# A change to a kernel

A Trainium2 kernel in raw Bass for eight cores. Each change is traced through the code before it is run; then its result is given, and at the end why.

## The inputs

From the reference program:

~~~python
D_MODEL = 1024
BATCH = 8
SEQ = 4096
DEPTH = 1
MLA_HEADS = 8
MLA_NOPE_DIM = 64
MLA_ROPE_DIM = 32
MLA_V_DIM = 64
MLA_Q_RANK = 384
MLA_KV_RANK = 256
MLA_QK_DIM = MLA_NOPE_DIM + MLA_ROPE_DIM
RET_HEADS = 4
RET_QK_DIM = 64
RET_V_DIM = 128
CHUNK = 128
Q_BLOCK = 128
MLA_WIDTH = MLA_HEADS * MLA_V_DIM
RET_WIDTH = RET_HEADS * RET_V_DIM
D_MIX = MLA_WIDTH + RET_WIDTH
IN_SPLITS = (MLA_Q_RANK, MLA_KV_RANK, MLA_ROPE_DIM,
             RET_HEADS * RET_QK_DIM, RET_HEADS * RET_QK_DIM, RET_WIDTH, RET_WIDTH)
IN_COLS = sum(IN_SPLITS)
D_FF = ((8 * D_MODEL + 3 * 256 - 1) // (3 * 256)) * 256
ROPE_BASE = 10000.0
EPS = 1e-6
kernel_name = "hybrid_mla_retention_sandwich_adaln"
def setup_inputs(seed: int = 0) -> dict:
    key = jax.random.key(seed)
    ks = jax.random.split(key, 24)
    L = DEPTH
    nrm = lambda k, shape, fan_in: jax.random.normal(k, shape, jnp.float32) * fan_in ** -0.5
    gain = lambda k, n: 1.0 + 0.05 * jax.random.normal(k, (L, n), jnp.float32)
    return {
        "x": jax.random.normal(ks[0], (BATCH, SEQ, D_MODEL), jnp.float32),
        "c": jax.random.normal(ks[1], (BATCH, D_MODEL), jnp.float32),
        "positions": (jax.random.randint(ks[2], (BATCH, 1), 0, 512, jnp.int32)
                      + jnp.arange(SEQ, dtype=jnp.int32)[None, :]),
        "w_ada": 0.5 * nrm(ks[3], (L, D_MODEL, 6 * D_MODEL), D_MODEL),
        "b_ada": 0.01 * jax.random.normal(ks[4], (L, 6 * D_MODEL), jnp.float32),
        "pre_norm_mix": gain(ks[5], D_MODEL),
        "w_in": nrm(ks[6], (L, D_MODEL, IN_COLS), D_MODEL),
        "q_a_norm": gain(ks[7], MLA_Q_RANK),
        "w_q_b": nrm(ks[8], (L, MLA_Q_RANK, MLA_HEADS * MLA_QK_DIM), MLA_Q_RANK),
        "kv_a_norm": gain(ks[9], MLA_KV_RANK),
        "w_kv_b": nrm(ks[10], (L, MLA_KV_RANK, MLA_HEADS * (MLA_NOPE_DIM + MLA_V_DIM)), MLA_KV_RANK),
        "mla_out_norm": gain(ks[11], MLA_WIDTH),
        "ret_gn_gain": gain(ks[12], RET_WIDTH),
        "w_out": nrm(ks[13], (L, D_MIX, D_MODEL), D_MIX),
        "post_norm_mix": gain(ks[14], D_MODEL),
        "pre_norm_ffn": gain(ks[15], D_MODEL),
        "w_gate": nrm(ks[16], (L, D_MODEL, D_FF), D_MODEL),
        "w_up": nrm(ks[17], (L, D_MODEL, D_FF), D_MODEL),
        "w_down": nrm(ks[18], (L, D_FF, D_MODEL), D_FF),
        "post_norm_ffn": gain(ks[19], D_MODEL),
    }
~~~

## The kernel

This version passes the check below. Parts that the changes do not touch are left out, as marked.

~~~python
import contextlib
import numpy as np
import concourse.bass as bass
import concourse.mybir as mybir
from concourse.bass_utils import run_bass_kernel_spmd
F32 = mybir.dt.float32
BF16 = mybir.dt.bfloat16
I32 = mybir.dt.int32
AF = mybir.ActivationFunctionType
ALU = mybir.AluOpType
T = 4096
D = 1024
NSB = 8
NTB = 32
DFF = 2816
NJ = 22
NZ = 2208
EPS = 1e-6
PI = float(np.pi)
TURN = 6.283185
SCALE = float(96 ** -0.5)
BASE = 16512
MAGIC = 12582912.0
GROUPS = [(0, 384), (384, 288), (672, 512), (1184, 512), (1696, 512)]
FCUTS = [(i * 512, 512) for i in range(5)] + [(2560, 256)]
ORDER = [7, 6, 5, 4, 3, 2, 1, 0]
ADA_AT = {5: 6, 8: 7, 11: 8, 14: 9, 16: 4, 18: 5, 20: 10, 22: 11}
def bcast(v, dims):
    return bass.AP(v.tensor, v.offset, [list(v.ap[0])] + [list(d) for d in dims])
def sm(m, name, i=None):
    a, n = {"gpre1": (0, 8), "gpre2": (8, 8), "qg": (16, 3), "kvg": (19, 2), "og": (21, 8), "bada": (29, 48), "dec": (77, 2), "epw": (79, 4)}[name]
    return m.smallc[:, a:a + n] if i is None else m.smallc[:, a + i:a + i + 1]
SHARED = {
# ... lines 34 to 39 left out
HOME = {n: k for k, v in SHARED.items() for n in v}
class Sig:
    def __init__(self, sem, name, known):
        self.sem, self.name, self.known = sem, name, known
        self.n = 0
        self.counts = {}
    def up(self, name, key, by):
        self.n += by
        assert (name, key) not in self.counts, (name, key)
        self.counts[name, key] = self.n
        return self.sem, by
class Port:
    def __init__(self, sig, name):
        self.sig, self.name = sig, name
    def up(self, key, by=1):
        return self.sig.up(self.name, key, by)
    def at(self, key):
        return self.sig.sem, 1 if self.sig.known is None else self.sig.known[self.name, key]
class Sigs:
    def __init__(self, nc, ctx, counts):
        self.nc, self.ctx, self.known = nc, ctx, counts
        self.sigs = {}
    def __getitem__(self, name):
        home = HOME.get(name, name)
        if home not in self.sigs:
            self.sigs[home] = Sig(self.ctx.enter_context(self.nc.semaphore(home)), home, None if self.known is None else self.known[home])
        return Port(self.sigs[home], name)
    def counts(self):
        return {k: s.counts for k, s in self.sigs.items()}
class Eng:
    def __init__(self, e):
        self.e = e
        self.passed = {}
    def wait_ge(self, sem, n):
        if self.passed.get(sem.name, 0) < n:
            self.passed[sem.name] = n
            self.e.wait_ge(sem, n)
    def matmul(self, out, lhsT, rhs, start, stop, **kw):
        return self.e.matmul(out, lhsT=lhsT, rhs=rhs, start=start, stop=stop, **kw)
    def transpose(self, out, in_, identity):
        return self.e.transpose(out=out, in_=in_, identity=identity)
    def act(self, out, in_, func, **kw):
        return self.e.activation(out=out, in_=in_, func=func, **kw)
    def tt(self, out, a, b, op):
        return self.e.tensor_tensor(out=out, in0=a, in1=b, op=op)
    def ts(self, out, a, s1, op0, s2=None, op1=None):
        if s2 is None:
            return self.e.tensor_scalar(out=out, in0=a, scalar1=s1, scalar2=None, op0=op0)
        return self.e.tensor_scalar(out=out, in0=a, scalar1=s1, scalar2=s2, op0=op0, op1=op1)
    def stt(self, out, a, s, b, op0, op1):
        return self.e.scalar_tensor_tensor(out=out, in0=a, scalar=s, in1=b, op0=op0, op1=op1)
    def cp(self, out, in_):
        return self.e.tensor_copy(out=out, in_=in_)
    def memset(self, ap, v):
        return self.e.memset(ap, v)
    def bn_stats(self, out, in_):
        return self.e.bn_stats(out=out, in_=in_)
    def bn_aggr(self, out, in_):
        return self.e.bn_aggr(out=out, in_=in_)
    def reciprocal(self, out, in_):
        return self.e.reciprocal(out=out, in_=in_)
    def dma(self, out, in_):
        return self.e.dma_start(out=out, in_=in_)
    def dmat(self, out, in_):
        return self.e.dma_start_transpose(out=out, in_=in_)
class Mem:
    def __init__(self, nc, psum):
        self.nc = nc
        self.n = 0
        self.PP = psum
        self.PS = [p[:, i * 512:(i + 1) * 512] for p in psum for i in range(2)]
        self.PB = [p.bitcast(BF16) for p in self.PS]
        K = 1024
        sb = self.sb
        self.at = 0
        c = self.small
        self.identb = c("identb", 128, BF16)
        self.trib = c("trib", 128, BF16)
        self.smallc = c("smallc", 83, F32)
        self.scb = c("scb", 8, BF16)
        self.cT, self.a1, self.sh1, self.a2, self.sh2, self.ogh = (c(n, 8, F32) for n in ("cT", "a1", "sh1", "a2", "sh2", "ogh"))
        self.mhalf, self.wk = (c(n, 4, F32) for n in ("mhalf", "wk"))
        self.quart = c("quart", 1, F32)
        self.invr = c("invr", 1, F32)
        self.xst = [c("xst", 2, F32) for i in range(2)]
        self.lst = [c("lst", 4, F32) for i in range(2)]
        self.ba = [c("ba", 8, F32) for i in range(2)]
        self.gs = [c("gs", 8, F32) for i in range(2)]
        self.yss, self.yrs = (c(n, 4, F32) for n in ("yss", "yrs"))
        self.rc = [c("rc", 4, F32) for i in range(2)]
        self.bag = [c("bag", 4, F32) for i in range(2)]
        self.st3 = [c("st3", 4, F32) for i in range(2)]
        self.xst2 = [c("xst2", 2, F32) for i in range(2)]
        assert self.at <= 2048, self.at
        self.Dm = sb("Dm", 2048, 512, F32)
        self.G1b = sb("G1b", 4096, D, F32)
        KB, VB, E, Z = 8 * K, 72 * K, 105 * K, 120 * K
        self.KT = [sb("KT", KB + t * 8 * K, 4096, BF16) for t in range(NSB)]
        self.V = [sb("V", VB + t * 4224, 2112, BF16) for t in range(NSB)]
        off = KB
        self.W1 = []
        for a, n in GROUPS:
            self.W1.append(sb("W1", off, 8 * n, BF16))
            off += 16 * n
        off = KB + 35 * K + 512
        self.hT = [sb("hT", off + i * 8 * K, 4096, BF16) for i in range(2)]
        self.wab = self.hT
        self.St = sb("St", off + 16 * K, 32 * 96, F32)
        self.waf = [sb("waf", VB + i * 16 * K, 4096, F32) for i in range(3)]
        self.wadab = sb("wadab", E, 4096, BF16)
        self.bb = sb("bb", E + 8 * K, 512, F32)
        self.gp = sb("gp", E + 10 * K, 512, F32)
        self.cqT = [sb("cqT", Z + i * 3 * K, 1536, BF16) for i in range(2)]
        self.ckT = [sb("ckT", Z + 6 * K + i * 2 * K, 1024, BF16) for i in range(2)]
        self.kpT = [sb("kpT", Z + 10 * K + i * K, 512, BF16) for i in range(2)]
        self.fC = sb("fC", Z + 12 * K, 512, F32)
        self.fS = sb("fS", Z + 14 * K, 512, F32)
        self.fN = sb("fN", Z + 16 * K, 512, F32)
        self.x = [sb("xt", Z + 18 * K + i * 4 * K, D, F32) for i in range(4)]
        self.xn = [sb("xn", Z + 34 * K + i * 2 * K, D, BF16) for i in range(6)]
        self.Ct = sb("Ct", Z + 46 * K, 32 * 48, F32)
        R = Z + 52 * K
        self.turn = sb("turn", R, 1536, F32)
        self.whole = sb("whole", R + 6 * K, 1536, F32)
        self.size = sb("size", R + 12 * K, 1536, F32)
        self.posr = sb("posr", R + 18 * K, 512, I32)
        self.posrf = sb("posrf", R + 20 * K, 512, F32)
        self.fturn = sb("fturn", R + 22 * K, 512, F32)
        self.fwhole = sb("fwhole", R + 24 * K, 512, F32)
        self.fsize = sb("fsize", R + 26 * K, 512, F32)
        self.posk = sb("posk", R + 28 * K + 256, 32, I32)
        self.posf = sb("posf", R + 28 * K + 512, 32, F32)
        self.invt = sb("invt", R + 28 * K, 48, F32)
        self.identf = sb("identf", R + 29 * K, 128, F32)
        self.trif = sb("trif", R + 29 * K + 512, 128, F32)
        self.r1 = sb("r1", R, 512, F32)
        self.r2 = sb("r2", R + 2 * K, 512, F32)
        X = VB + 24 * K
        def ring(m, name, at, ex, cols, dt, size):
            return [sb(name, at + i * size if i < m else ex + (i - m) * size, cols, dt) for i in range(4)]
        self.rqk = ring(3, "rqk", R + 4 * K, X, 512, BF16, K)
        self.sg = ring(3, "sg", R + 11 * K, X + K, 512, F32, 2 * K)
        self.cqn = ring(2, "cqn", R + 33 * K, X + 3 * K, 384, BF16, 768)
        self.ckn = ring(1, "ckn", R + 35 * K + 256, X + 3 * K + 1536, 256, BF16, 512)
        self.kpn = ring(2, "kpn", off + 28 * K + 256, X + 6 * K, 32, BF16, 64)
        self.rv = [sb("rv", R + 7 * K + i * K, 512, BF16) for i in range(4)]
        self.scm = sb("scm", R + 19 * K, 512, BF16)
        self.bd = [sb("bd", R + 20 * K + i * K, 512, BF16) for i in range(3)]
        self.rkT = [sb("rkT", R + 23 * K + i * 512, 256, BF16) for i in range(3)]
        self.Sf = sb("Sf", R + 25 * K, 256, F32)
        self.Sbf = [sb("Sbf", R + 26 * K + i * 512, 256, BF16) for i in range(2)]
# ... lines 191 to 216 left out
        self.ynb = [self.ynb2 + [y.bitcast(BF16)[:, i * 512:(i + 1) * 512] for i in range(2)] for y in self.Y]
        self.yT = [sb("yT", VB + 7 * 4224 + i * 2 * K, 1024, BF16) for i in range(2)]
        self.xt3 = [sb("xt3", KB + 56 * K + i * 4 * K, D, F32) for i in range(2)]
        self.bst = [sb("bst", R + 34 * K + i * 64, 12, F32) for i in range(2)]
        self.ybs = sb("ybs", R + 34 * K + 128, 24, F32)
        self.yba = sb("yba", R + 34 * K + 256, 8, F32)
        v = [VB + i * 4224 for i in range(8)]
        k = [KB + i * 8 * K for i in range(8)]
        self.Wg = [sb("Wg", o, 4096 if i < 5 else 2048, BF16) for i, o in enumerate((k[6], k[4], k[2], Z + 34 * K, Z + 18 * K, E + 8 * K))]
        self.Wu = [sb("Wu", o, 4096 if i < 5 else 2048, BF16) for i, o in enumerate((k[5], k[3], k[1], E, k[0], v[2]))]
# ... lines 227 to 235 left out
    def small(self, name, cols, dt):
        self.at += 32 * (-(-cols * (2 if dt == BF16 else 4) // 32))
        return self.sb(name, self.at - 32 * (-(-cols * (2 if dt == BF16 else 4) // 32)), cols, dt)
    def sb(self, name, off, cols, dt):
        self.n += 1
        assert off + cols * (2 if dt == BF16 else 4) <= 212800, (name, off)
        return self.nc.alloc_sbuf_tensor_at(f"{name}_{self.n}", [128, cols], dt, offset=BASE + off)[:, :]
    def rg(self, lst, m, tb):
        return lst[tb] if tb < 4 else lst[tb % m]
# ... lines 245 to 270 left out
    def __init__(self, banks, free):
        self.banks, self.free, self.n = banks, free, 0
    def take(self, sig, key):
        b = self.banks[self.n % len(self.banks)]
        self.n += 1
        was = []
        for x in b if isinstance(b, tuple) else (b,):
            if x in self.free:
                was.append(self.free[x])
            self.free[x] = sig, key
        return b, was
class Take:
    def __init__(self, sig, key):
        self.sig, self.key = sig, key
def short(si):
    return si >= 5
def copied(si):
    return not short(si + 1)
def qn_sig(s, pair):
    return "qn_act" if (s, pair) == (7, 0) or short(ORDER.index(s) - 1) and s < 7 else "qn"
def kg_sig(pair, t):
    return "kg_act" if pair == 0 and t % 2 == 0 else "kg_dve"
def yT_sig(si):
    return "yT_act" if short(si + 1) and si < 7 else "yT"
def score_items():
    out = []
    for si, s in enumerate(ORDER):
        for h in range(8):
            k = 4 * s
            if short(si):
                it = [((0, kb, 0),) for kb in range(k + 1)] + [((0, k + 1, 128), (384, k + 3, 384)), ((0, k + 2, 256),)]
            else:
                it = [((0, kb, 0), (512, kb + 1, 0)) for kb in range(0, k, 2)]
                it += [((0, k, 0), (512, k + 1, 128)), ((0, k + 2, 256), (256, k + 3, 384))]
            out += [(si, h, parts, n == 0, n == len(it) - 1) for n, parts in enumerate(it)]
    return out
ITEMS = score_items()
LAST = [max(i for i, x in enumerate(ITEMS) if x[0] == si) for si in range(NSB)]
LAG = 3
def cost(u):
    return {"kg": 512, "qn": 512, "qpe": 512, "oproj": 512, "opre": 1024}.get(u[0], 0)
def pieces(u, n, take):
    return [u + (c, n, take if c == 0 else None) for c in range(n)]
def outproj(si):
    def half(j, hf):
        t = Take("mixc" if copied(si) else "mix", (si, j, hf))
        return pieces(("oproj", si, j, hf), 8, t)
# ... lines 318 to 331 left out
def q_steps(s):
    n = [pieces(("qn", s, pair), 3, Take(qn_sig(s, pair), (s, pair))) for pair in range(4)]
    r = [pieces(("qpe", s, q4, sw), 3, Take("qt", (s, q4, sw))) for q4 in range(2) for sw in range(2)]
    return r[0] + r[1] + n[0] + n[1] + r[2] + r[3] + n[2] + n[3] + ([("ql", s - 1)] if s else [])
def weave(units, other):
    q = iter(other)
    out = []
    for u in units:
        out.append(u if u else next(q, None))
    return [u for u in out if u] + list(q)
# ... lines 342 to 349 left out
    def place(u):
        if u[0] == "opre":
            u = u[:-1] + (fr.take(u[-1].sig, u[-1].key),)
        elif isinstance(u[-1], Take):
            u = u[:-1] + (fr.take(u[-1].sig, u[-1].key),)
            held[u[:-3]] = u[-1][0]
        elif u[-1] is None:
            u = u[:-1] + ((held[u[:-3]], []),)
        if u[0] == "ofin":
            u += tuple(held["oproj", u[1], u[2], hf] for hf in range(2))
        p.append(u)
    def kg(pair, t):
        return pieces(("kg", pair, t), 2, Take(kg_sig(pair, t), (t, pair)))
# ... lines 363 to 446 left out
FLOADS = {1: [("u", 3), ("g", 5)], 2: [("g", 0)], 3: [("u", 0)], 4: [("g", 1)], 5: [("u", 1)], 6: [("g", 2), ("u", 5)], 7: [("u", 2), ("g", 4)]}
DLOADS = {8: 0, 10: 1, 12: 3, 14: 4, 17: 5}
LATE = {6: [("g", 3)]}
def p_banks(plan):
    z = [(s[1], s[2]) for s in plan if s[0] == "z"]
    return {k: i % 4 for i, k in enumerate(z)}, {k: z[i - 4] if i >= 4 else None for i, k in enumerate(z)}
def pe_project(pe, m, G, plan):
    PS, PB = m.PS, m.PB
# ... lines 455 to 461 left out
    for ch in range(4):
        wab = m.wab[ch % 2]
        for e in ("dve", "act", "pool"):
            pe.wait_ge(*G["wab_" + e].at(ch))
        for q in range(4):
            for k in range(8):
                x = pe.matmul(PS[7][:, ch * 4 + q:ch * 4 + q + 1], wab[:, k * 512 + q * 128:k * 512 + (q + 1) * 128], m.scb[:, k:k + 1], k == 0, k == 7)
        x.then_inc(*G["ada_full"].up(ch))
    pe_steps(pe, m, G, plan)
def pe_steps(pe, m, G, plan, banks=p_banks(p_plan())):
    PS, PB = m.PS, m.PB
    zb, zprev = banks
    for kind, *a in plan:
        if kind == "z":
            t, g = a
            sb, j = t // 4, t % 4
            hT = m.hT[sb % 2]
            n = GROUPS[g][1]
            if sb == 0:
                pe.wait_ge(*G["hT0_act"].at(0))
# ... lines 482 to 570 left out
def pe_attend(pe, m, G, plan):
    PS, PB = m.PS, m.PB
    def free(was):
        for name, key in was:
            pe.wait_ge(*G[name].at(key))
    for kind, *a in plan:
# ... lines 577 to 591 left out
        elif kind in ("qn", "qpe"):
# ... lines 593 to 605 left out
        elif kind == "S":
# ... lines 607 to 612 left out
            Q = m.Q[si % 2]
# ... lines 614 to 643 left out
        elif kind == "oproj":
            si, j, hf, c, n, (bk, was) = a
            free(was)
            pe.wait_ge(*G[yT_sig(si)].at((si, j)))
            pe.wait_ge(*G["wo"].at(15))
            x = pe.matmul(PS[bk], m.yT[j % 2][:, c * 128:(c + 1) * 128], m.Wo[c][:, hf * 512:(hf + 1) * 512], c == 0, c == 7)
            if c == 7:
                x.then_inc(*G["mix_full"].up((si, j, hf)))
        elif kind == "gu":
            n, jj, *bks = a
            g_, q = jj // 4, jj % 4
            w = 4 if g_ < 5 else 2
            h2T = m.h2T[n % 2]
            pe.wait_ge(*G["fh"].at((n, 7)))
            pe.wait_ge(*G[f"wgu{g_}_in"].at(("g" if g_ == 3 else "u", g_)))
            for nm, W, (bk, was) in (("g", m.Wg, bks[0]), ("u", m.Wu, bks[1])):
                free(was)
                for c in range(8):
                    x = pe.matmul(PS[bk], W[g_][:, c * w * 128 + q * 128:c * w * 128 + (q + 1) * 128], bcast(h2T[:, c * 128:c * 128 + 1], [[D, 4], [1, 128]]), c == 0, c == 7)
                x.then_inc(*G["gate" if nm == "g" else "up"].up((n, jj)))
        elif kind == "dn":
            n, j, *bks = a
            pe.wait_ge(*G["h1"].at((n, NJ - 1)))
            for hf, (bk, was) in enumerate(bks):
                free(was)
                for q in range(NJ):
                    pe.wait_ge(*G[f"wd{q // 8}_in"].at(("d", q // 8 * 2 + 1)))
                    x = pe.matmul(PS[bk], m.h1T[q][:, j * 128:(j + 1) * 128], m.Wd[q // 4][:, q % 4 * D + hf * 512:q % 4 * D + (hf + 1) * 512], q == 0, q == NJ - 1)
                x.then_inc(*G["down"].up((n, j, hf)))
def act_project(act, m, G, plan):
    PS, PB = m.PS, m.PB
    act.wait_ge(*G["small_in"].at("all"))
    act.act(m.scb, m.cT, AF.Silu).then_inc(*G["scb"].up(0))
    act_x(act, m, G, "xq", 0)
    act_x(act, m, G, "xq", 1)
    act_x(act, m, G, "xs", 0)
    act_x(act, m, G, "xq", 2)
    act_x(act, m, G, "xs", 1)
    act_x(act, m, G, "xq", 3)
    act_x(act, m, G, "xs", 2)
    act_x(act, m, G, "xs", 3)
    for ch in range(4):
        act.wait_ge(*G[f"ada_in{ch % 3}"].at(ch))
        if ch > 1:
            act.wait_ge(*G["ada_full"].at(ch - 2))
        act.act(m.wab[ch % 2][:, 1024:2048], m.waf[ch % 3][:, 1024:2048], AF.Copy).then_inc(*G["wab_act"].up(ch))
        if ch == 1:
            act.wait_ge(*G["turn"].at(0))
            act.act(m.size, m.turn, AF.Abs).then_inc(*G["size"].up(0))
            act.wait_ge(*G["turn"].at(1))
            act.act(m.fsize, m.fturn, AF.Abs).then_inc(*G["size"].up(1))
            act.wait_ge(*G["size"].at(1))
            act.act(m.Ct, m.size, AF.Sin, scale=-TURN, bias=m.quart)
            S4 = m.St.rearrange("p (t f) -> p t f", t=32)
            s3 = m.turn.rearrange("p (t f) -> p t f", t=32)
            act.act(S4[:, :, 0:32], s3[:, :, 0:32], AF.Sin, scale=-TURN)
            act.act(S4[:, :, 32:64], s3[:, :, 0:32], AF.Sin, scale=TURN)
            act.act(S4[:, :, 64:80], s3[:, :, 32:48], AF.Sin, scale=-TURN)
            act.act(S4[:, :, 80:96], s3[:, :, 32:48], AF.Sin, scale=TURN)
            act.act(m.fC, m.fsize, AF.Sin, scale=-TURN, bias=m.quart)
            act.act(m.fS, m.fturn, AF.Sin, scale=TURN)
            act.act(m.fN, m.fturn, AF.Sin, scale=-TURN).then_inc(*G["tables"].up(0))
    act.wait_ge(*G["a1"].at(0))
    for j in range(4):
        act.wait_ge(*G["xT_full"].at(j))
    for c in (2, 3, 6, 7):
        x = act.act(bcast(m.hT[0][:, c * 128:c * 128 + 1], [[D, 4], [1, 128]]), PB[c // 2][:, c % 2 * 512:c % 2 * 512 + 512].rearrange("p (j n) -> p j n", j=4),
                    AF.Identity, scale=m.a1[:, c:c + 1], bias=m.sh1[:, c:c + 1])
    x.then_inc(*G["hT0_act"].up(0))
    act_steps(act, m, G, plan)
def act_x(act, m, G, kind, t):
    xt, xn, st = m.x[t % 4], m.xn[t % 6], m.xst[t % 2]
    if kind == "xq":
        act.wait_ge(*G[f"x_in{t % 4}"].at(t))
        if t > 5:
            act.wait_ge(*(G["xT_full"].at(t - 6) if t < 10 else G[f"hT_in{(t - 6) // 4 % 2}"].at((t - 6) // 4 * 4 + 3)))
        if t > 1:
            act.wait_ge(*G["xn"].at(t - 2))
        act.act(xn, xt, AF.Square, scale=1.0 / 32.0, accum_out=st[:, 0:1]).then_inc(*G["xq"].up(t))
    else:
        act.wait_ge(*G["xr"].at(t))
        act.act(xn, xt, AF.Copy, scale=st[:, 1:2]).then_inc(*G["xn"].up(t))
def act_steps(act, m, G, plan, banks=p_banks(p_plan())):
    PS, PB = m.PS, m.PB
    zb = banks[0]
    for kind, *a in plan:
        if kind in ("xq", "xs"):
            act_x(act, m, G, kind, a[0])
# ... lines 732 to 749 left out
        elif kind == "n":
            t, = a
            act.wait_ge(*G["lr"].at(t))
            if t > 3:
                act.wait_ge(*G["lat_b"].at(t - 1))
            act.act(m.rg(m.cqn, 2, t), PS[zb[t, 0]][:, 0:384], AF.Copy, scale=m.lst[t % 2][:, 2:3]).then_inc(*G["cqn"].up(t))
        elif kind == "lat":
            t, = a
            sb, j = t // 4, t % 4
            act.wait_ge(*G["lat_a"].at(t))
            if t > 2:
                act.wait_ge(*G["sc_full"].at(t - 3))
            act.act(m.rkT[t % 3], PB[4][:, 0:256], AF.Copy)
            if sb > 1:
                act.wait_ge(*G[f"lat_out{sb % 2}"].at(sb - 2))
            act.act(m.ckT[sb % 2].rearrange("p (c n) -> p c n", c=2)[:, :, j * 128:(j + 1) * 128], PB[4][:, 256:512].rearrange("p (c n) -> p c n", c=2),
                    AF.Copy).then_inc(*G["lat_act"].up(t))
        elif kind == "v":
            t, = a
            j = t % 4
            act.wait_ge(*G["v_full"].at(t))
            act.act(bcast(m.V[t // 4][:, j * 528:j * 528 + 1], [[66, 8], [1, 64]]), PS[6].rearrange("p (h v) -> p h v", h=8),
                    AF.Copy).then_inc(*G["v_act"].up(t))
        elif kind == "yn":
            t, = a
# ... lines 775 to 781 left out
def act_attend(act, m, G, plan):
    PS = m.PS
    for kind, *a in plan:
        if kind in ("lat", "v", "yn"):
            act_steps(act, m, G, [(kind, *a)])
        elif kind == "kg" and kg_sig(a[0], a[1]) == "kg_act" and a[2] == 1:
            pair, t, c, n, (bk, was) = a
            act.wait_ge(*G["kg_full"].at((t, pair)))
            for e in range(2):
                h = pair * 2 + e
                x = act.act(m.KT[t][0:64, h * 512:(h + 1) * 512], PS[bk][e * 64:(e + 1) * 64, :], AF.Copy)
            x.then_inc(*G["kg_act"].up((t, pair)))
        elif kind == "qn" and qn_sig(a[0], a[1]) == "qn_act" and a[2] == 2:
# ... lines 795 to 798 left out
            for e in range(2):
                h = pair * 2 + e
                x = act.act(m.Q[ORDER.index(s) % 2][0:64, h * 512:(h + 1) * 512], PS[bk][e * 64:(e + 1) * 64, :], AF.Copy)
            x.then_inc(*G["qn_act"].up((s, pair)))
        elif kind == "E":
# ... lines 804 to 811 left out
            elif i == 4:
                act.wait_ge(*G["ro_full"].at(31))
                act.wait_ge(*G["u_full"].at(31))
            act.act(m.PT[i % 6][:, 0:n], m.PP[bks[0] // 2][:, bks[0] % 2 * 512:bks[0] % 2 * 512 + n], AF.Exp, scale=SCALE).then_inc(*G["e"].up(i))
        elif kind == "opre" and yT_sig(a[0]) == "yT_act":
            si, j, (bk, was) = a
            act.wait_ge(*G["yT_full"].at((si, j)))
            act.wait_ge(*G["mix_full"].at((si, j - 2, 1) if j > 1 else (si - 1, j + 2, 1)))
            act.act(m.yT[j % 2], m.PB[bk][:, 0:1024], AF.Copy).then_inc(*G["yT_act"].up((si, j)))
        elif kind == "fq":
            n, j = a
            i = n * 4 + j
            act.wait_ge(*G["xa_in"].at(i))
            if i > 1:
                act.wait_ge(*G[f"h2_in{i % 2}"].at(i - 2))
            act.act(m.xn2[i % 2], m.xa, AF.Square, scale=1.0 / 32.0, accum_out=m.xst2[i % 2][:, 0:1]).then_inc(*G["fq"].up(i))
        elif kind == "gu":
            n, jj, (gb, _), _ = a
            act.wait_ge(*G["gate"].at((n, jj)))
            i = n * NJ + jj
            if i > 1:
                act.wait_ge(*G["h1"].at(((i - 2) // NJ, (i - 2) % NJ)))
            act.act(m.sgt[i % 2], PS[gb], AF.Silu).then_inc(*G["sgt"].up((n, jj)))
        elif kind == "dn":
            n, j, *bks = a
            st = m.st3[j % 2]
            for hf, (bk, _) in enumerate(bks):
                act.wait_ge(*G["down"].at((n, j, hf)))
                if n or j:
                    act.wait_ge(*G["oadd"].at((n, j - 1, 1) if j else (n - 1, 3, 1)))
                act.act(m.t4[:, hf * 512:(hf + 1) * 512], PS[bk], AF.Square, scale=1.0 / 32.0, accum_out=st[:, hf:hf + 1]).then_inc(*G["dsq"].up((n, j, hf)))
def dve_project(dve, m, G, plan):
    PS, PB = m.PS, m.PB
    dve.wait_ge(*G["ident_in"].at(0))
    dve.cp(m.identb, m.identf).then_inc(*G["consts_dve"].up("identb"))
    dve.memset(m.mhalf, -0.5)
    dve.memset(m.quart, PI / 2).then_inc(*G["consts_dve"].up("scalars"))
    dve.wait_ge(*G["pos_in"].at("all"))
    dve.cp(m.trib, m.trif)
    dve.cp(m.posf, m.posk)
    dve.cp(m.posrf, m.posr).then_inc(*G["pos"].up(0))
    for ch in range(4):
        dve.wait_ge(*G[f"ada_in{ch % 3}"].at(ch))
        if ch > 1:
            dve.wait_ge(*G["ada_full"].at(ch - 2))
        dve.cp(m.wab[ch % 2][:, 0:1024], m.waf[ch % 3][:, 0:1024])
        dve.cp(m.wab[ch % 2][:, 2048:3072], m.waf[ch % 3][:, 2048:3072]).then_inc(*G["wab_dve"].up(ch))
        if ch == 0:
            dve.wait_ge(*G["pos"].at(0))
            dve.tt(m.turn.rearrange("p (t f) -> p t f", t=32), bcast(m.posf, [[1, 32], [0, 48]]), bcast(m.invt, [[0, 32], [1, 48]]), ALU.mult).then_inc(*G["ang"].up(0))
            dve.ts(m.fturn, m.posrf, m.invr, ALU.mult).then_inc(*G["ang"].up(1))
            dve.wait_ge(*G["ang"].at(0))
            dve.ts(m.whole, m.turn, MAGIC, ALU.add, -MAGIC, ALU.add).then_inc(*G["ang"].up(2))
            dve.wait_ge(*G["ang"].at(1))
            dve.ts(m.fwhole, m.fturn, MAGIC, ALU.add, -MAGIC, ALU.add).then_inc(*G["ang"].up(3))
            dve.wait_ge(*G["ang"].at(2))
            dve.tt(m.turn, m.turn, m.whole, ALU.subtract).then_inc(*G["turn"].up(0))
            dve.wait_ge(*G["ang"].at(3))
            dve.tt(m.fturn, m.fturn, m.fwhole, ALU.subtract).then_inc(*G["turn"].up(1))
    dve.wait_ge(*G["ada_full"].at(3))
    dve.tt(m.sh1, PS[7][:, 0:8], sm(m, "bada")[:, 0:8], ALU.add)
    dve.tt(m.a1, PS[7][:, 8:16], sm(m, "bada")[:, 8:16], ALU.add).then_inc(*G["a1_sum"].up(0))
    dve.wait_ge(*G["a1_sum"].at(0))
    dve.stt(m.a1, m.a1, 1.0, sm(m, "gpre1"), ALU.add, ALU.mult).then_inc(*G["a1"].up(0))
    dve.wait_ge(*G["a1"].at(0))
    dve.wait_ge(*G["xT_full"].at(3))
    for c in (0, 1, 4, 5):
        x = dve.ts(bcast(m.hT[0][:, c * 128:c * 128 + 1], [[D, 4], [1, 128]]), PB[c // 2][:, c % 2 * 512:c % 2 * 512 + 512].rearrange("p (j n) -> p j n", j=4),
                   m.a1[:, c:c + 1], ALU.mult, m.sh1[:, c:c + 1], ALU.add)
    x.then_inc(*G["hT0_dve"].up(0))
    dve.wait_ge(*G["tables"].at(0))
    dve.memset(m.Sf, 0.0).then_inc(*G["sf0"].up(0))
    dve_steps(dve, m, G, plan)
def dve_steps(dve, m, G, plan, banks=p_banks(p_plan())):
    PS, PB = m.PS, m.PB
    zb = banks[0]
    for kind, *a in plan:
        if kind == "z":
            t, g = a
            Z = PS[zb[t, g]]
            if g == 1:
                dve.wait_ge(*G["sq"].at((t, 1)))
                dve.wait_ge(*G["tables"].at(0))
                if t > 0:
                    dve.wait_ge(*G["kpn"].at(t - 1))
                zk = Z[:, 256:288]
                dve.tt(m.kp1.rearrange("p (a f) -> p a f", a=2), zk.rearrange("p (a f) -> p a f", a=2),
                       bcast(m.Ct[:, t * 48 + 32:t * 48 + 33], [[0, 2], [1, 16]]), ALU.mult)
                dve.tt(m.kp2.rearrange("p (a f) -> p a f", a=2), bass.AP(zk.tensor, zk.offset + 16, [list(zk.ap[0]), [-16, 2], [1, 16]]),
# ... lines 901 to 936 left out
        elif kind == "lat":
# ... lines 938 to 946 left out
            for e in range(2):
                dve.cp(b4[e * 64:(e + 1) * 64, :, e * 128:(e + 1) * 128], p4[e * 64:(e + 1) * 64])
            if sb > 1:
                dve.wait_ge(*G[f"lat_out{sb % 2}"].at(sb - 2))
            dve.cp(m.cqT[sb % 2].rearrange("p (c n) -> p c n", c=3)[:, :, j * 128:(j + 1) * 128], PB[5][:, 256:640].rearrange("p (c n) -> p c n", c=3))
            dve.cp(m.kpT[sb % 2][0:32, j * 128:(j + 1) * 128], PB[5][0:32, 640:768]).then_inc(*G["lat_dve"].up(t))
        elif kind == "ra":
            t, = a
# ... lines 955 to 997 left out
def dve_attend(dve, m, G, plan):
    PS, PB = m.PS, m.PB
    for kind, *a in plan:
        if kind in ("lat", "v", "ra", "rb", "gs", "ada"):
            dve_steps(dve, m, G, [(kind, *a)])
        elif kind == "kg" and kg_sig(a[0], a[1]) == "kg_dve" and a[2] == 1:
            pair, t, c, n, (bk, was) = a
            dve.wait_ge(*G["kg_full"].at((t, pair)))
            for e in range(2):
                h = pair * 2 + e
                x = dve.cp(m.KT[t][0:64, h * 512:(h + 1) * 512], PS[bk][e * 64:(e + 1) * 64, :])
            x.then_inc(*G["kg_dve"].up((t, pair)))
        elif kind == "qpe" and a[3] == 2:
# ... lines 1011 to 1018 left out
        elif kind == "qn" and qn_sig(a[0], a[1]) == "qn" and a[2] == 2:
# ... lines 1020 to 1023 left out
            for e in range(2):
                h = pair * 2 + e
                x = dve.cp(m.Q[ORDER.index(s) % 2][0:64, h * 512:(h + 1) * 512], PS[bk][e * 64:(e + 1) * 64, :])
            x.then_inc(*G["qn"].up((s, pair)))
        elif kind == "PV" and ITEMS[a[0]][4]:
# ... lines 1029 to 1045 left out
        elif kind == "ystat":
            si, = a
            Y = m.Y[si % 2]
# ... lines 1049 to 1074 left out
        elif kind == "opre" and yT_sig(a[0]) == "yT":
# ... lines 1076 to 1079 left out
            elif si == 0:
                dve.wait_ge(*G["pv"].at(LAST[0]))
            dve.cp(m.yT[j % 2], PB[bk][:, 0:1024]).then_inc(*G["yT"].up((si, j)))
        elif kind == "oproj" and a[3] == 7:
            si, j, hf, c, n, (bk, was) = a
# ... lines 1085 to 1088 left out
            if copied(si):
                if j or si:
                    dve.wait_ge(*G["x1a"].at((si, j - 1, hf) if j else (si - 1, 3, hf)))
                else:
                    dve.wait_ge(*G["wo"].at(15))
                dve.cp(m.mixt[hf], PS[bk]).then_inc(*G["mixc"].up((si, j, hf)))
                dve.wait_ge(*G["mixc"].at((si, j, hf)))
            dve.bn_stats(bst[:, hf * 6:(hf + 1) * 6], m.mixt[hf] if copied(si) else PS[bk]).then_inc(*G["bst"].up((si, j, hf)))
# ... lines 1097 to 1109 left out
            n, j = a
            i = n * 4 + j
            dve.wait_ge(*G["fr"].at(i))
            dve.ts(m.xn2[i % 2], m.xa, m.xst2[i % 2][:, 1:2], ALU.mult).then_inc(*G["xn2"].up(i))
        elif kind == "fh":
            n, c = a
            h2T = m.h2T[n % 2]
            for j in range(4):
                dve.wait_ge(*G[f"h2_in{j % 2}"].at(n * 4 + j))
            v = bcast(h2T[:, c * 128:c * 128 + 1], [[D, 4], [1, 128]])
            dve.ts(v, v, m.a2[:, c:c + 1], ALU.mult, m.sh2[:, c:c + 1], ALU.add).then_inc(*G["fh"].up((n, c)))
        elif kind == "gu":
            n, jj, _, (ub, _) = a
            dve.wait_ge(*G["sgt"].at((n, jj)))
            dve.wait_ge(*G["up"].at((n, jj)))
            if n > 0:
                dve.wait_ge(*G["down"].at((n - 1, 3, 1)))
            dve.tt(m.h1T[jj], PS[ub], m.sgt[(n * NJ + jj) % 2], ALU.mult).then_inc(*G["h1"].up((n, jj)))
        elif kind == "dn":
            n, j, *bks = a
            dve.wait_ge(*G["dr"].at((n, j)))
            dve.wait_ge(*G["g2b_in"].at(0))
            for hf, (bk, _) in enumerate(bks):
                hs = slice(hf * 512, (hf + 1) * 512)
                dve.stt(m.t4[:, hs], PS[bk], m.st3[j % 2][:, 2:3], m.G2b[:, hs], ALU.mult, ALU.mult).then_inc(*G["dt"].up((n, j, hf)))
def pool_project(pool, m, G, dr, plan):
    def rstd(o, i, n, sig, key):
        pool.ts(o, i, EPS, ALU.add, 1.0, ALU.mult).then_inc(*G[sig + "_eps"].up(key))
        pool.wait_ge(*G[sig + "_eps"].at(key))
        pool.tt(o, o, m.mhalf[:, 0:n], ALU.pow).then_inc(*G[sig].up(key))
    def x_rstd(t):
        pool.wait_ge(*G["xq"].at(t))
        rstd(m.xst[t % 2][:, 1:2], m.xst[t % 2][:, 0:1], 1, "xr", t)
    def w1_load(g):
        a, n = GROUPS[g]
        for hf in range(2):
            pool.dma(m.W1[g][:, hf * 4 * n:(hf + 1) * 4 * n], bass.AP(dr["w1"].tensor, a * D + hf * 512 * n, [[4 * n, 128], [1, 4 * n]])).then_inc(
                *G[f"w1_in{g}"].up(g if hf else (g, "half"), 16))
    pool.wait_ge(*G["consts_dve"].at("scalars"))
    for t in range(4):
        x_rstd(t)
    for ch in range(4):
        pool.wait_ge(*G[f"ada_in{ch % 3}"].at(ch))
        if ch > 1:
            pool.wait_ge(*G["ada_full"].at(ch - 2))
        pool.cp(m.wab[ch % 2][:, 3072:4096], m.waf[ch % 3][:, 3072:4096]).then_inc(*G["wab_pool"].up(ch))
        if ch == 0:
            w1_load(0)
            w1_load(1)
        elif ch == 1:
            w1_load(2)
        elif ch == 2:
            w1_load(3)
            w1_load(4)
    pool.wait_ge(*G["tables"].at(0))
    for b in m.bd:
        pool.memset(b, 0.0)
    pool.memset(m.Sbf[0], 0.0).then_inc(*G["consts_pool"].up("bd"))
    pool.wait_ge(*G["consts_pool"].at("bd"))
    pool.wait_ge(*G["wk_in"].at("all"))
    for c in range(2):
        x = pool.ts(m.Wv[:, c * 512:(c + 1) * 512], m.Wvf[:, c * 512:(c + 1) * 512], sm(m, "kvg", c), ALU.mult, 0.0, ALU.add)
    x.then_inc(*G["wv"].up(0))
    pool.ts(m.ogh[:, 0:4], sm(m, "og")[:, 0:4], 1.0, ALU.mult, 0.0, ALU.add)
    pool.ts(m.ogh[:, 4:8], sm(m, "og")[:, 4:8], 0.5, ALU.mult, 0.0, ALU.add).then_inc(*G["consts_pool"].up("S"))
    pool_steps(pool, m, G, dr, plan)
def pool_steps(pool, m, G, dr, plan):
    def rstd(o, i, n, sig, key):
        pool.ts(o, i, EPS, ALU.add, 1.0, ALU.mult).then_inc(*G[sig + "_eps"].up(key))
        pool.wait_ge(*G[sig + "_eps"].at(key))
        pool.tt(o, o, m.mhalf[:, 0:n], ALU.pow).then_inc(*G[sig].up(key))
    for kind, *a in plan:
        if kind == "xq":
            t, = a
            pool.wait_ge(*G["xq"].at(t))
            rstd(m.xst[t % 2][:, 1:2], m.xst[t % 2][:, 0:1], 1, "xr", t)
        elif kind == "z" and a[1] == 1:
            t = a[0]
            lst = m.lst[t % 2]
            pool.wait_ge(*G["sq"].at((t, 1)))
            if t > 1:
                pool.wait_ge(*G["cqn"].at(t - 2))
            rstd(lst[:, 2:4], lst[:, 0:2], 2, "lr", t)
            pool.wait_ge(*G["kp"].at(t))
            if t > 3:
                pool.wait_ge(*G["lat_b"].at(t - 2))
            pool.tt(m.rg(m.kpn, 2, t), m.kp1, m.kp2, ALU.add).then_inc(*G["kpn"].up(t))
        elif kind == "z" and a[1] == 2:
            t = a[0]
            pool.wait_ge(*G["rr"].at(t))
            if t > 3:
                pool.wait_ge(*G["u_full"].at(t - 3))
            pool.tt(m.rg(m.rqk, 3, t), m.r1, m.r2, ALU.add).then_inc(*G["rqk"].up(t))
        elif kind == "ra":
            t, = a
            pool.wait_ge(*G["sf"].at(t))
            if t > 0:
                pool.wait_ge(*G["ro_full"].at(t - 1))
            pool.cp(m.Sbf[(t + 1) % 2], m.Sf).then_inc(*G["sbf"].up(t))
        elif kind == "rb":
            t, = a
# ... lines 1211 to 1226 left out
        elif kind == "n" and a[0] + 1 in ADA_AT:
            ch = ADA_AT[a[0] + 1]
            pool.wait_ge(*G["ada_full"].at(([3] + list(ADA_AT.values()))[list(ADA_AT.values()).index(ch)]))
            pool.dma(m.wadab, dr["w_ada"][ch]).then_inc(*G["wadab_in"].up(ch, 16))
        elif kind == "bws":
            i, = a
# ... lines 1233 to 1304 left out
                pool.wait_ge(*G["qp"].at((0, 1)))
                pool.wait_ge(*G["qn_full"].at((0, 3)))
                pool.wait_ge(*G["qp_out1"].at(0))
            elif (w, g) in (("d", 0), ("d", 1)):
                pool.wait_ge(*G["mix_full"].at((7, 3, 1)))
            elif (w, g) == ("d", 3):
                pool.wait_ge(*G["yT_full"].at((7, 3)))
            elif (w, g) == ("d", 4):
                pool.wait_ge(*G["x1_out0"].at((7, 2)))
                pool.wait_ge(*G["x1_out1"].at((7, 3)))
            else:
                pool.wait_ge(*G["pv"].at(LAST[{("g", 0): 1, ("u", 0): 2, ("g", 1): 3, ("u", 1): 4, ("g", 2): 5, ("u", 5): 5, ("u", 2): 6, ("g", 4): 6, ("u", 4): 7, ("d", 2): 7}[w, g]]))
            n = 4 if g < 5 else 2
            dst = {"g": m.Wg, "u": m.Wu, "d": m.Wd}[w][g]
            pool.dma(dst, bass.AP(dr["w" + w].tensor, g * 512 * D, [[n * D, 128], [1, n * D]])).then_inc(*G[f"wd{g // 2}_in" if w == "d" else f"wgu{g}_in"].up((w, g), 16))
        elif kind == "fq":
            n, j = a
            i = n * 4 + j
            st = m.xst2[i % 2]
            pool.wait_ge(*G["fq"].at(i))
            pool.ts(st[:, 1:2], st[:, 0:1], EPS, ALU.add, 1.0, ALU.mult).then_inc(*G["fr_eps"].up(i))
            pool.wait_ge(*G["fr_eps"].at(i))
            pool.tt(st[:, 1:2], st[:, 1:2], m.mhalf[:, 0:1], ALU.pow).then_inc(*G["fr"].up(i))
        elif kind == "dn":
            n, j, *_ = a
            st = m.st3[j % 2]
            pool.wait_ge(*G["dsq"].at((n, j, 1)))
            pool.tt(st[:, 2:3], st[:, 0:1], st[:, 1:2], ALU.add).then_inc(*G["dr_sum"].up((n, j)))
            pool.wait_ge(*G["dr_sum"].at((n, j)))
            pool.ts(st[:, 2:3], st[:, 2:3], EPS, ALU.add, 1.0, ALU.mult).then_inc(*G["dr_eps"].up((n, j)))
            pool.wait_ge(*G["dr_eps"].at((n, j)))
            pool.tt(st[:, 2:3], st[:, 2:3], m.mhalf[:, 0:1], ALU.pow).then_inc(*G["dr"].up((n, j)))
            xb = m.xb[j % 2]
            pool.wait_ge(*G[f"xb_in{j % 2}"].at((n, j)))
            for hf in range(2):
                hs = slice(hf * 512, (hf + 1) * 512)
                pool.wait_ge(*G["dt"].at((n, j, hf)))
                pool.tt(xb[:, hs], xb[:, hs], m.t4[:, hs], ALU.add).then_inc(*G["oadd"].up((n, j, hf)))
def sp_project(sp, m, G, dr, plan):
    def load_x(t):
        sp.dma(m.x[t % 4], dr["x"][t * 128:(t + 1) * 128, :]).then_inc(*G[f"x_in{t % 4}"].up(t, 16))
    def load_ada(ch):
        sp.dma(m.waf[ch % 3], dr["w_ada"][ch]).then_inc(*G[f"ada_in{ch % 3}"].up(ch, 16))
    sp.dma(m.cT, dr["cT"]).then_inc(*G["small_in"].up("cT", 16))
    sp.dma(m.smallc, dr["smallc"]).then_inc(*G["small_in"].up("all", 16))
    sp.dma(m.identf, dr["ident"]).then_inc(*G["ident_in"].up(0, 16))
    for t in range(4):
        load_x(t)
    load_ada(0)
    sp.dma(m.posk, dr["posT"]).then_inc(*G["pos_in"].up("posk", 16))
    sp.dma(m.posr, bass.AP(dr["pos"].tensor, 0, [[512, 8], [0, 16], [1, 512]])).then_inc(*G["pos_in"].up("posr", 16))
    sp.dma(m.invt, bass.AP(dr["invt"].tensor, 0, [[0, 128], [1, 48]])).then_inc(*G["pos_in"].up("invt", 16))
    sp.dma(m.invr, dr["invr"]).then_inc(*G["pos_in"].up("invr", 16))
    sp.dma(m.trif, dr["tri"]).then_inc(*G["pos_in"].up("all", 16))
    load_ada(1)
    load_ada(2)
    sp.dma(m.Dm, dr["dmask"]).then_inc(*G["wk_in"].up("dm", 16))
    sp.dma(m.wk, dr["wkc"]).then_inc(*G["wk_in"].up("wk", 16))
    for e in ("dve", "act", "pool"):
        sp.wait_ge(*G["wab_" + e].at(0))
    load_ada(3)
    sp.wait_ge(*G["xn"].at(3))
    sp.dma(m.Wvf.rearrange("p (c n) -> p c n", c=2), dr["wkv"][:, 512:1024].rearrange("(c p) n -> p c n", p=128)).then_inc(*G["wk_in"].up("all", 16))
    for t in range(3):
        load_x(t + 4)
    sp.wait_ge(*G["wv"].at(0))
    load_x(7)
    sp_steps(sp, m, G, dr, plan)
def sp_steps(sp, m, G, dr, plan):
    for kind, *a in plan:
        if kind == "xs":
            t, = a
            sb, j = t // 4, t % 4
            sp.wait_ge(*G["xn"].at(t))
            sp.wait_ge(*G["z_full"].at((4 * (sb - 2) + 3, 4)) if sb > 1 else G["ada_full"].at(3))
            sp.dmat(m.hT[sb % 2][:, j * D:(j + 1) * D].rearrange("p (c n) -> p c n", c=8), m.xn[t % 6]).then_inc(*G[f"hT_in{sb % 2}"].up(t, 16))
            if t + 4 < NTB:
                sp.dma(m.x[t % 4], dr["x"][(t + 4) * 128:(t + 5) * 128, :]).then_inc(*G[f"x_in{t % 4}"].up(t + 4, 16))
        elif kind == "lat" and a[0] % 4 == 3:
            sb = a[0] // 4
            i = sb % 2
            sp.wait_ge(*G["lat_act"].at(a[0]))
            sp.wait_ge(*G["lat_dve"].at(a[0]))
            sp.dma(dr["ckT"][sb], m.ckT[i]).then_inc(*G[f"lat_out{i}"].up((sb, "ck"), 16))
            sp.dma(dr["cqT"][sb], m.cqT[i]).then_inc(*G[f"lat_out{i}"].up((sb, "cq"), 16))
            sp.dma(dr["kpT"][:, sb * 512:(sb + 1) * 512], m.kpT[i][0:32, :]).then_inc(*G[f"lat_out{i}"].up(sb, 16))
        elif kind == "yn":
            t, = a
            sp.wait_ge(*G["ym"].at(t))
            sp.dma(dr["yg"][t * 128:(t + 1) * 128, :], m.yo[t % 2]).then_inc(*G[f"yg_out{t % 2}"].up(t, 16))
        elif kind == "n" and ADA_AT.get(a[0] + 1) in (4, 5, 10, 11):
            ch = ADA_AT[a[0] + 1]
            hf = ch % 2
            if ch != 4:
                sp.wait_ge(*G["g_ready"].at({5: 4, 10: 5, 11: 10}[ch]))
            if ch == 11:
                sp.wait_ge(*G["g2_out"].at(10))
            nm = "gpost1" if ch < 6 else "gpost2"
            sp.dma(m.gp, bass.AP(dr[nm].tensor, hf * 512, [[0, 128], [1, 512]])).then_inc(*G["bb_in"].up((ch, "gp"), 16))
            sp.dma(m.bb, bass.AP(dr["b_ada"].tensor, ch * 512, [[0, 128], [1, 512]])).then_inc(*G["bb_in"].up(ch, 16))
        elif kind == "sg" and ADA_AT.get(a[0]) in (10, 11):
            ch = ADA_AT[a[0]]
            hf = ch % 2
# ... lines 1408 to 1521 left out
def sp_load_xb(sp, m, G, dr, n, j):
    tb = ORDER[n] * 4 + j
    if n or j > 1:
        sp.wait_ge(*G[f"stored{j % 2}"].at((n, j - 2) if j > 1 else (n - 1, j + 2)))
    else:
        sp.wait_ge(*G["x1_out1"].at((7, 3)))
        sp.wait_ge(*G["pv"].at(LAST[7]))
    sp.dma(m.xb[j % 2], dr["x1"][tb * 128:(tb + 1) * 128, :]).then_inc(*G[f"xb_in{j % 2}"].up((n, j), 16))
def build(counts):
    nc = bass.Bass("TRN2", target_bir_lowering=False)
    dr = {}
    def DI(name, shape, dt=F32):
        dr[name] = nc.dram_tensor(name, shape, dt, kind="ExternalInput").ap()
# ... lines 1535 to 1537 left out
    DI("posT", [128, 32], I32)
    DI("w_ada", [12, 128, 4096])
    DI("b_ada", [1, 6 * D])
    DI("gpost1", [1, D])
# ... lines 1542 to 1556 left out
    dr["out"] = nc.dram_tensor("out", [T, D], F32, kind="ExternalOutput").ap()
    dr["x1"] = nc.dram_tensor("x1_scr", [T, D], F32).ap()
    dr["g2"] = nc.dram_tensor("g2_scr", [128, D], F32).ap()
    dr["yg"] = nc.dram_tensor("yg_scr", [T, 512], BF16).ap()
    dr["cqT"] = nc.dram_tensor("cq_scr", [NSB, 128, 3 * 512], BF16).ap()
    dr["ckT"] = nc.dram_tensor("ck_scr", [NSB, 128, 2 * 512], BF16).ap()
    dr["kpT"] = nc.dram_tensor("kp_scr", [32, T], BF16).ap()
    dr["tab"] = nc.dram_tensor("tab_scr", [3, 128, 512], F32).ap()
    with contextlib.ExitStack() as ctx:
        psum = [ctx.enter_context(nc.psum_tensor(f"banks{i}", [128, 1024], F32))[:, :] for i in range(4)]
        G = Sigs(nc, ctx, counts)
# ... lines 1568 to 1572 left out
            def _(e):
                pe = Eng(e)
                pe_project(pe, m, G, pplan)
                pe_attend(pe, m, G, aplan)
            @block.scalar
            def _(e):
                act = Eng(e)
                act_project(act, m, G, pplan)
                act_attend(act, m, G, aplan)
            @block.vector
            def _(e):
                dve = Eng(e)
                dve_project(dve, m, G, pplan)
                dve_attend(dve, m, G, aplan)
            @block.gpsimd
            def _(e):
                pool = Eng(e)
                pool_project(pool, m, G, dr, pplan)
                pool_attend(pool, m, G, dr, aplan)
            @block.sync
            def _(e):
                sp = Eng(e)
                sp_project(sp, m, G, dr, pplan)
                sp_attend(sp, m, G, dr, aplan)
    return nc, G.counts()
def build_nc():
    counts = build(None)[1]
    return build(counts)[0]
def _consts():
# ... lines 1602 to 1620 left out
    invr = (np.tile(inv_m, 8) / (2 * np.pi))[:, None].astype(f)
    return dict(ident=ident, tri=tri, dmask=dm.reshape(128, 512).astype(f), wkc=wkc.astype(f), invt=invt, invr=invr), epw.astype(f), dec.astype(f)
def _colmajor(v, n):
    return np.ascontiguousarray(np.asarray(v, np.float32).reshape(n, 128).T)
def _blocks(w, rows, cuts):
    out = []
    for a, n in cuts:
        for r in range(0, w.shape[0], rows):
            out.append(w[r:r + rows, a:a + n].reshape(rows // 128, 128, n).transpose(1, 0, 2).reshape(-1))
    return np.ascontiguousarray(np.concatenate(out))
def _prep_shared(inp):
# ... lines 1632 to 1650 left out
    sh = dict(
        w_ada=_blocks(np.asarray(inp["w_ada"], f)[0], D, [(i * 512, 512) for i in range(12)]).reshape(12, 128, 4096),
        b_ada=np.ascontiguousarray(bada[None, :]),
        smallc=np.ascontiguousarray(smallc),
        gpost1=np.ascontiguousarray(np.asarray(inp["post_norm_mix"], f)[0][None, :]),
        gpost2=np.ascontiguousarray(np.asarray(inp["post_norm_ffn"], f)[0][None, :]),
        w1=_blocks(w_in, 512, GROUPS)[None], wq=wq, wkv=wkv,
        wout=np.ascontiguousarray(np.asarray(inp["w_out"], f)[0]),
        wg=_blocks(np.asarray(inp["w_gate"], f)[0], D, FCUTS)[None],
# ... lines 1660 to 1678 left out
_NC = None
def kernel(**inputs):
    global _NC
    if _NC is None:
        _NC = build_nc()
    maps = make_in_maps(inputs, list(range(8)))
    res = run_bass_kernel_spmd(_NC, maps, core_ids=list(range(8)))
    return np.stack([np.asarray(r["out"], np.float32) for r in res.results], axis=0)
~~~

## The check

Each version is built for the chip and then run in the instruction-level simulator with its race detector on. The run must end, and the outputs must be finite and agree with the reference within bounds. A version can fail by a data race, a semaphore race, a deadlock, NaN or inf, wrong values, a read of memory that it has not written, or a refusal by the build. The simulator fills memory that was never written with NaN and refuses most reads of bytes that still belong to an earlier tile.

## Change 1, to the kernel above

~~~diff
--- before.py
+++ after.py
@@ -145,7 +145,7 @@
         self.hT = [sb("hT", off + i * 8 * K, 4096, BF16) for i in range(2)]
         self.wab = self.hT
         self.St = sb("St", off + 16 * K, 32 * 96, F32)
-        self.waf = [sb("waf", VB + i * 16 * K, 4096, F32) for i in range(3)]
+        self.waf = [sb("waf", o, 4096, F32) for o in (VB, VB + 16 * K, VB + 32 * K, KB + 16 * GROUPS[3][0])]
         self.wadab = sb("wadab", E, 4096, BF16)
         self.bb = sb("bb", E + 8 * K, 512, F32)
         self.gp = sb("gp", E + 10 * K, 512, F32)
@@ -683,10 +683,10 @@
     act_x(act, m, G, "xs", 2)
     act_x(act, m, G, "xs", 3)
     for ch in range(4):
-        act.wait_ge(*G[f"ada_in{ch % 3}"].at(ch))
+        act.wait_ge(*G[f"ada_in{ch}"].at(ch))
         if ch > 1:
             act.wait_ge(*G["ada_full"].at(ch - 2))
-        act.act(m.wab[ch % 2][:, 1024:2048], m.waf[ch % 3][:, 1024:2048], AF.Copy).then_inc(*G["wab_act"].up(ch))
+        act.act(m.wab[ch % 2][:, 1024:2048], m.waf[ch][:, 1024:2048], AF.Copy).then_inc(*G["wab_act"].up(ch))
         if ch == 1:
             act.wait_ge(*G["turn"].at(0))
             act.act(m.size, m.turn, AF.Abs).then_inc(*G["size"].up(0))
@@ -851,11 +851,11 @@
     dve.cp(m.posf, m.posk)
     dve.cp(m.posrf, m.posr).then_inc(*G["pos"].up(0))
     for ch in range(4):
-        dve.wait_ge(*G[f"ada_in{ch % 3}"].at(ch))
+        dve.wait_ge(*G[f"ada_in{ch}"].at(ch))
         if ch > 1:
             dve.wait_ge(*G["ada_full"].at(ch - 2))
-        dve.cp(m.wab[ch % 2][:, 0:1024], m.waf[ch % 3][:, 0:1024])
-        dve.cp(m.wab[ch % 2][:, 2048:3072], m.waf[ch % 3][:, 2048:3072]).then_inc(*G["wab_dve"].up(ch))
+        dve.cp(m.wab[ch % 2][:, 0:1024], m.waf[ch][:, 0:1024])
+        dve.cp(m.wab[ch % 2][:, 2048:3072], m.waf[ch][:, 2048:3072]).then_inc(*G["wab_dve"].up(ch))
         if ch == 0:
             dve.wait_ge(*G["pos"].at(0))
             dve.tt(m.turn.rearrange("p (t f) -> p t f", t=32), bcast(m.posf, [[1, 32], [0, 48]]), bcast(m.invt, [[0, 32], [1, 48]]), ALU.mult).then_inc(*G["ang"].up(0))
@@ -1149,16 +1149,18 @@
     for t in range(4):
         x_rstd(t)
     for ch in range(4):
-        pool.wait_ge(*G[f"ada_in{ch % 3}"].at(ch))
+        pool.wait_ge(*G[f"ada_in{ch}"].at(ch))
         if ch > 1:
             pool.wait_ge(*G["ada_full"].at(ch - 2))
-        pool.cp(m.wab[ch % 2][:, 3072:4096], m.waf[ch % 3][:, 3072:4096]).then_inc(*G["wab_pool"].up(ch))
-        if ch == 0:
+        pool.cp(m.wab[ch % 2][:, 3072:4096], m.waf[ch][:, 3072:4096]).then_inc(*G["wab_pool"].up(ch))
+        if ch == 1:
             w1_load(0)
             w1_load(1)
-        elif ch == 1:
+        elif ch == 2:
             w1_load(2)
-        elif ch == 2:
+        elif ch == 3:
+            for e in ("dve", "act", "pool"):
+                pool.wait_ge(*G["wab_" + e].at(3))
             w1_load(3)
             w1_load(4)
     pool.wait_ge(*G["tables"].at(0))
@@ -1344,7 +1346,7 @@
     def load_x(t):
         sp.dma(m.x[t % 4], dr["x"][t * 128:(t + 1) * 128, :]).then_inc(*G[f"x_in{t % 4}"].up(t, 16))
     def load_ada(ch):
-        sp.dma(m.waf[ch % 3], dr["w_ada"][ch]).then_inc(*G[f"ada_in{ch % 3}"].up(ch, 16))
+        sp.dma(m.waf[ch], dr["w_ada"][ch]).then_inc(*G[f"ada_in{ch}"].up(ch, 16))
     sp.dma(m.cT, dr["cT"]).then_inc(*G["small_in"].up("cT", 16))
     sp.dma(m.smallc, dr["smallc"]).then_inc(*G["small_in"].up("all", 16))
     sp.dma(m.identf, dr["ident"]).then_inc(*G["ident_in"].up(0, 16))
@@ -1358,11 +1360,9 @@
     sp.dma(m.trif, dr["tri"]).then_inc(*G["pos_in"].up("all", 16))
     load_ada(1)
     load_ada(2)
+    load_ada(3)
     sp.dma(m.Dm, dr["dmask"]).then_inc(*G["wk_in"].up("dm", 16))
     sp.dma(m.wk, dr["wkc"]).then_inc(*G["wk_in"].up("wk", 16))
-    for e in ("dve", "act", "pool"):
-        sp.wait_ge(*G["wab_" + e].at(0))
-    load_ada(3)
     sp.wait_ge(*G["xn"].at(3))
     sp.dma(m.Wvf.rearrange("p (c n) -> p c n", c=2), dr["wkv"][:, 512:1024].rearrange("(c p) n -> p c n", p=128)).then_inc(*G["wk_in"].up("all", 16))
     for t in range(3):
~~~

### Trace

1. Hunks in order.
 - `Mem.__init__`: `waf` goes from three 16 KiB slots to four; the new fourth starts at `KB + 16 * GROUPS[3][0]`.
 - `act_project`: waits `ada_in{ch}` instead of `ada_in{ch % 3}` and reads `waf[ch]` columns 1024 to 2047.
 - `dve_project`: the same renaming, columns 0 to 1023 and 2048 to 3071.
 - `pool_project`: the same renaming, columns 3072 to 4095. The `w1_load` calls move: 0 and 1 after ch 1, 2 after ch 2, 3 and 4 after ch 3, the last behind waits on `wab_dve`, `wab_act`, `wab_pool` at 3.
 - `sp_project`, `load_ada`: writes `waf[ch]`, increments `ada_in{ch}` by 16.
 - `sp_project`, body: `load_ada(3)` moves before the `Dm` and `wk` loads; the three waits on `wab_*` at 0 are removed.

2. The bytes of `waf[3]`. `GROUPS[3][0]` is 1184, so the start is KB + 18944. 4096 F32 columns are 16384 bytes, so the end is KB + 35328. The `W1` loop places group g at KB + 16 * a with 16 * n bytes: `W1[0]` KB..KB+6144, `W1[1]` to KB+10752, `W1[2]` to KB+18944, `W1[3]` to KB+27136, `W1[4]` to KB+35328. So `waf[3]` covers exactly `W1[3]` and `W1[4]`, nothing of `W1[2]`. `hT[0]`, also `wab[0]`, starts at KB + 35 * 1024 + 512 = KB + 36352, 1024 bytes above. No space limit is approached: the end is 8192 + 35328 bytes. The offset is a multiple of 4, legal for F32.

3. Do other owners of those bytes use them early? `KT[2]` to `KT[4]` span KB+16K to KB+40K, so they overlap, and they also overlap `W1`. `KT` writes printed are in `act_attend` and `dve_attend`, at `kg`, after projection. `W1` itself occupies these bytes through projection, so any owner that lived there at load time would have to end before the `W1` load. The buffers in lines 191 to 216 are left out; whether one of them sits here before the first `w1_load` is not visible.

4. Loads against reads of `waf[3]`. SP: `load_ada(3)` writes it and increments `ada_in3` by 16 under key 3. Readers: ACT, DVE and Pool each wait `ada_in3` at 3, value 16 if that name has a semaphore of its own. `Sig.up` stores `(name, key)` = ("ada_in3", 3) and `Port.at` looks up the same pair, so no missing key. For ch 0, 1, 2 the names match likewise. Each name now gets one DMA only, so no two DMAs in flight share one count; that meets the Trainium skill's DMA page, which says only the full 16 per in-flight buffer means the data landed.

5. Readers against the overwriting `w1_load(3)`, `w1_load(4)`. Pool trip ch = 3: wait `ada_in3`, wait `ada_full` at 1, copy with `wab_pool` up(3), then wait `wab_dve`, `wab_act`, `wab_pool` at 3, then the DMAs. DVE makes two copies at ch 3: columns 0 to 1023 without increment, then 2048 to 3071 with `wab_dve`. Can the first still be reading when the increment fires? The Trainium skill gives VectorE a strict FIFO queue, and its DRAIN warning concerns visibility of a write to a following read, whereas here the first copy's reads precede the second copy's completion. The PE's existing wait on `wab_dve` rests on the same second increment for both halves. ACT's reading copy carries its own increment. Pool's own copy runs on eight cores without a barrier, and the self wait on `wab_pool` at 3 covers it. The overwrite is ordered after all four reads, and after the write of `waf[3]` through the `ada_in3` wait.

6. Does moving the W1 loads close a cycle? Pool ch 2 needs `ada_full` at 0, from the PE after `wab_*` at 0. Pool ch 3 needs `ada_full` at 1, after `wab_*` at 1. DVE ch 3 needs `ada_in3` and `ada_full` at 1. ACT ch 3 needs the same, after the ch 1 block that waits `turn` 0 and 1, which DVE produces in ch 0 from `pos`, and `size`, its own increment. The printed PE ada loop waits only on `wab_*`. None of these wait for `w1_in*` in printed lines; PE lines 455 to 461, before that loop, are left out. The z matmuls that consume `W1` come in `pe_steps`, after all four ada chunks. Pool's new waits at ch 3 are thus on work that goes ahead by itself. Next comes `pool.wait_ge(tables)`, filled by ACT in ch 1. No cycle.

7. Early W1 reads: `W1[0]` and `W1[1]` now arrive later than before. The semaphores `w1_in{g}` keep their names and both halves, so values stay 16 and 32 per group if not shared; the consuming waits are left out (lines after 480), and they count by key, not time.

8. The removed SP waits. They ordered everything after them behind `wab_*` at 0. What follows: `wait xn(3)`, then the `Wvf` load, then `load_x` 4, 5, 6, then `wait wv(0)`, `load_x(7)`. `load_x(4)` writes `x[0]`; `xn` 0 is before `xn` 3 on ACT, so x[0..2] are read out. The place of `Wvf` is left out; the waits on `xn` at 3 before it and `wv` at 0 before `load_x(7)` fit a slot in `x[3]`, and it cannot have needed the `wab` wait for `waf[0]`, since the old `load_ada(3)` was filling `waf[0]` at that point. Later `dmat` into `hT` waits `ada_full` at 3 for sb 1, so it stays behind every use of `wab`. The `Dm` and `wk` loads never stood behind the removed waits.

9. Is `waf[0]` now released differently? Its last reader is ch 0 instead of ch 3, so later users at VB (`V[0]` to `V[3]`) have only more room. `waf[1]` and `waf[2]` keep their last reads, chunks 1 and 2. The ring extras at X = VB + 24K lie in `waf[1]`, and `wadab` at E = 105K lies in `waf[2]` (104K to 120K); both are written in steps after chunk 3.

10. Semaphore sharing. `SHARED` is left out, so whether `ada_in3` has a home is unseen; `HOME.get(name, name)` gives it a fresh semaphore otherwise, one more than before. The core has 256, of which some are reserved, and the total here cannot be formed. If `wab_*` or `ada_in0` share a home, the counts recompute from the first build, and the pool's new wait for the third `wab` value is the same value the PE already waits on. No printed line makes such a wait ambiguous.

11. Weighing. No certain fault was found. The riskiest new access is the DMA of `W1[3]` and `W1[4]` over `waf[3]`, closed by the pool waits on all three `wab_*` at 3. What remains is unseen: the semaphore total and the hidden buffer offsets. The expectation is that the version passes.

Verdict before the run: it passes the check (chance of passing: 85 in 100).

### Result

The version passed the check. It also gave the right result on a Trainium2 chip.

## Why change 1 passed

A near version failed with a data race:

~~~text
RaceCondition: Single-core race (core 0)
WRITE(W1_55_97) without proper synchronization with prior op READ(waf_62_104) which is Pool instruction #22, but this WRITE is only synchronized with Pool instructions through #14. The current op is SDMA packets on SWDGE queue 0 (qPoolDynamic) engines 0,1,2,3,4,5,6,7,8,9,10,11,12,13,14,15 (#9 on engine 0).
Prior Instruction I-22590 :  PL TensorCopy out=[dt.bfloat16@hT_57_99_set+3072:[[4096, 128], [1, 1024]]] in=[dt.float32@waf_62_104_set+3072:[[4096, 128], [1, 1024]]]  update:S[wab_pool]++1
[cut]
~~~

From that version to this one:

~~~diff
--- before.py
+++ after.py
@@ -1160,5 +1160,5 @@
             w1_load(2)
         elif ch == 3:
-            for e in ("dve", "act"):
+            for e in ("dve", "act", "pool"):
                 pool.wait_ge(*G["wab_" + e].at(3))
             w1_load(3)
~~~

The easiest place to break is the reuse of `waf[3]` by the group weights. `waf[3]` starts at `KB + 16 * GROUPS[3][0]` = KB + 18944 and takes 16384 bytes, up to KB + 35328. That is exactly `W1[3]` (8192 bytes) plus `W1[4]` (8192 bytes). So `w1_load(3)` and `w1_load(4)` overwrite bytes that DVE, ACT and Pool read in their ch 3 copies.

The line that keeps it right is `for e in ("dve", "act", "pool"):` with `pool.wait_ge(*G["wab_" + e].at(3))`, placed before the two loads. The near version had `("dve", "act")`. Its message names a WRITE to W1 by SWDGE queue 0 against the Pool READ of waf by I-22590, a TensorCopy at column 3072 that updates `wab_pool`. That is Pool's own `pool.cp(m.wab[ch % 2][:, 3072:4096], m.waf[ch][:, 3072:4096])`. The message says the write was synchronized only through Pool instruction #14, while the read is #22.

So standing earlier in Pool's program order did not count as finished before Pool's own DMA wrote. The message supplies this rule; the Trainium skill agrees that a Pool completion gates only what waits on its semaphore. Since `waf[0]` is no longer reloaded, `load_ada(3)` needs no `wab_*` wait at 0.

The trace in hindsight. The forecast was right. Step 5 decided it: "the self wait on `wab_pool` at 3 covers it", which is the very wait whose absence raced in the near version. Step 2's numbers recount: 8192 + 8192 = 16384, ending at KB + 35328, 1024 bytes below `hT[0]` at KB + 36352.

One detail is miscounted: step 10 calls the Pool's new wait one for "the third `wab` value", but `.at(3)` is the fourth increment, after chunks 0 to 3. It is still the value the PE waits on at its ch 3, so the argument stands. Steps 3, 6, 7, 8 and 10 rested partly on left-out lines: owners in lines 191 to 216, PE lines before the ada loop, the `w1_in` waits, the place of `Wvf`, and `SHARED`. The result settles these doubts in the simulator, and the chip run gave the right result too.

To carry over. When a DMA issued from Pool's queue overwrites a buffer that a Pool copy just read, check for a wait that covers that copy, such as one on its own semaphore, or an explicit drain, as well as for waits on the other readers; Pool's program order does not stand in for it.
